# A change to a kernel

A Trainium2 kernel in raw Bass. Each change is traced through the code before it is run; then its result is given, and at the end why.

## The inputs

From the reference program:

~~~python
D_MODEL = 1024
BATCH = 1
SEQ = 512
DEPTH = 1
GRID_W = 64
NA_HEADS = 8
NA_HEAD_DIM = 64
NA_WIDTH = NA_HEADS * NA_HEAD_DIM
NA_WIN_ROWS = 8
NA_WIN_COLS = 16
DIFF_HEADS = 4
DIFF_HEAD_DIM = 64
DIFF_V_DIM = 2 * DIFF_HEAD_DIM
DIFF_QK = DIFF_HEADS * 2 * DIFF_HEAD_DIM
DIFF_WIDTH = DIFF_HEADS * DIFF_V_DIM
MIX_WIDTH = NA_WIDTH + DIFF_WIDTH
IN_WIDTH = 3 * NA_WIDTH + 2 * DIFF_QK + DIFF_WIDTH
IN_SPLITS = (NA_WIDTH, 2 * NA_WIDTH, 3 * NA_WIDTH, 3 * NA_WIDTH + DIFF_QK, 3 * NA_WIDTH + 2 * DIFF_QK)
ATTN_BLOCK = 128
T5_BUCKETS = 32
T5_MAX_DIST = 128
PEER_HEADS = 8
PEER_NKEYS = 128
PEER_N = PEER_NKEYS * PEER_NKEYS
PEER_DKEY = 256
PEER_TOPK = 16
PEER_CHUNK = 128
LN_EPS = 1e-5
DN_ALPHA = (2.0 * DEPTH) ** 0.25
DN_BETA = (8.0 * DEPTH) ** -0.25
NEG_BIG = -1e30
kernel_name = "hybrid_natten_diffattn_peer_encoder"
_drawn_inputs = setup_inputs
def setup_inputs(seed: int = 0) -> dict:
    key = jax.random.key(seed)
    ks = jax.random.split(key, 24)
    nrm = jax.random.normal
    f32 = jnp.float32
    d = D_MODEL
    return {
        "x": nrm(ks[0], (BATCH, SEQ, d), f32),
        "c": nrm(ks[1], (BATCH, d), f32),
        "w_ada": nrm(ks[2], (DEPTH, d, 6 * d), f32) * (0.2 * d ** -0.5),
        "b_ada": nrm(ks[3], (DEPTH, 6 * d), f32) * 0.01,
        "w_in": nrm(ks[4], (DEPTH, d, IN_WIDTH), f32) * d ** -0.5,
        "w_out": nrm(ks[5], (DEPTH, MIX_WIDTH, d), f32) * (MIX_WIDTH ** -0.5 * DN_BETA),
        "na_rpb": nrm(ks[6], (DEPTH, NA_HEADS, 2 * NA_WIN_ROWS - 1, 2 * NA_WIN_COLS - 1), f32) * 0.1,
        "t5_bias": nrm(ks[7], (T5_BUCKETS, DIFF_HEADS), f32) * 0.1,
        "lambda_q1": nrm(ks[8], (DEPTH, DIFF_HEAD_DIM), f32) * 0.1,
        "lambda_k1": nrm(ks[9], (DEPTH, DIFF_HEAD_DIM), f32) * 0.1,
        "lambda_q2": nrm(ks[10], (DEPTH, DIFF_HEAD_DIM), f32) * 0.1,
        "lambda_k2": nrm(ks[11], (DEPTH, DIFF_HEAD_DIM), f32) * 0.1,
        "diff_subln": 1.0 + 0.02 * nrm(ks[12], (DEPTH, DIFF_V_DIM), f32),
        "ln1_g": 1.0 + 0.02 * nrm(ks[13], (DEPTH, d), f32),
        "ln1_b": 0.02 * nrm(ks[14], (DEPTH, d), f32),
        "w_query": nrm(ks[15], (DEPTH, d, PEER_HEADS * PEER_DKEY), f32) * d ** -0.5,
        "sub_keys": nrm(ks[16], (DEPTH, 2, PEER_NKEYS, PEER_DKEY // 2), f32) * (PEER_DKEY // 2) ** -0.5,
        "expert_down": nrm(ks[17], (DEPTH, PEER_N, d), f32) * d ** -0.5,
        "expert_up": nrm(ks[18], (DEPTH, PEER_N, d), f32) * DN_BETA,
        "ln2_g": 1.0 + 0.02 * nrm(ks[19], (DEPTH, d), f32),
        "ln2_b": 0.02 * nrm(ks[20], (DEPTH, d), f32),
    }
def setup_inputs(seed=0):
    import zlib
    import numpy as np
    out = dict(_drawn_inputs(seed))
    spreads = {}
    factors = {'na_rpb': 2.71,
     'lambda_k1': 4.971,
     'lambda_q2': 5.427,
     'diff_subln': 2.797,
     'ln2_g': 2.835,
     'ln2_b': 2.949}
    for name, (base, spread) in spreads.items():
        noise = np.random.default_rng([zlib.crc32(name.encode()), seed]).standard_normal(out[name].shape)
        drawn = base * np.exp(spread * noise) if base else spread * noise
        out[name] = __import__('jax').numpy.asarray(drawn.astype(out[name].dtype))
    for name, factor in factors.items():
        out[name] = (out[name] * factor).astype(out[name].dtype)
    return out
~~~

## The kernel

This version passes the check below. Parts that the changes do not touch are left out, as marked.

~~~python
import math
from contextlib import ExitStack
import numpy as np
import concourse.bass as bass
from concourse import mybir
F32 = mybir.dt.float32
U32 = mybir.dt.uint32
ALU = mybir.AluOpType
ACT = mybir.ActivationFunctionType
AX_X = mybir.AxisListType.X
P = 128
D = 1024
SEQ = 512
TILES = SEQ // P
KB = D // P
HALF = 512
GRID_W = 64
GRID_H = SEQ // GRID_W
NA_HEADS, DH = 8, 64
WIN_ROWS, WIN_COLS = 8, 16
RPB_R, RPB_C = 2 * WIN_ROWS - 1, 2 * WIN_COLS - 1
DIFF_HEADS = 4
T5_BUCKETS, T5_MAX_DIST = 32, 128
PEER_HEADS, NKEYS, TOPK = 8, 128, 16
LN_EPS = 1e-5
ALPHA = 2.0 ** 0.25
LAMBDA_INIT = 0.8 - 0.6 * math.exp(-0.0)
NEG_BIG = -1e30
REMOVED = -3.4e38
T5_SPAN = SEQ + 3 * (P // 8)
T5_COPIES = P // GRID_H
COLS = P // GRID_H
OCTET = 8 * GRID_H
NEAR = [[0, 1, 2, 3], [2, 3, 4, 1], [4, 5, 6, 3], [4, 5, 6, 7]]
WINDOW = 4 * OCTET
NA_ROW = NA_HEADS * RPB_R * 8
BANKS, ATT_BANKS = 6, 8
WSLOTS = 5
HEADS = TILES * PEER_HEADS
SETS = HEADS * TOPK
ADA_CHUNKS, IN_CHUNKS = 12, 6
ADA_FIRST = 4
IN_ORDER = [2, 5, 3, 4, 0, 1]
STREAM = [("ada", i) for i in range(ADA_FIRST)]
for _i in range(IN_CHUNKS):
    STREAM += [("proj", IN_ORDER[_i])] + [("ada", i) for i in range(ADA_FIRST + 2 * _i, min(ADA_FIRST + 2 * _i + 2, ADA_CHUNKS))]
CHUNKS = len(STREAM)
HEAD_ORDER = [0, 1, 8, 2, 3, 9, 4, 5, 10, 6, 7, 11]
ATT = [(t, h) for t in range(TILES) for h in HEAD_ORDER]
STREAM_LOADS = [len(range(i, CHUNKS, WSLOTS)) for i in range(WSLOTS)]
NA_SLOT = 0
T5_SLOT = 3
OUT_SLOT = [2, 4]
QUERY_SLOT = [1, 0] + OUT_SLOT
PLACES = 8
QUARTER = 4
UP_LAG = QUARTER + 3
FIRST_UP = 14
def maps_of(a):
    return 1 if ATT[a][1] < NA_HEADS else 2
NA_TABLE = [0, 1, 1, 0]
NA_LOAD = [0, 1, 1, 2]
def key_blocks(a):
    return WINDOW // P if ATT[a][1] < NA_HEADS else SEQ // P
def octet_runs(t):
    near = NEAR[t]
    return [(near[0], 4, 0)] if t in (0, TILES - 1) else [(near[0], 3, 0), (near[3], 1, 3)]
FIRST_TILE = {16: [("mix_t", (0, 0)), ("mix_t", (0, 1)), ("out", (0, 0))], 17: [("out", (0, 1))],
              25: [("u_first", (0,)), ("u_first", (1,))],
              26: [("query", (0, 0, 0, 1))], 27: [("query", (0, 1, 0, 1))], 28: [("query", (0, 2, 0, 1))],
              29: [("query", (0, 3, 0, 1))], 30: [("key_scores", (0, 0))]}
LN_FIRST = {18: (0,), 19: (1,), 20: (2, 3, 4), 21: (5,), 22: (6, 7)}
CHOOSE_FIRST = {32 + i: (i // 8, 2 * (i % 8)) for i in range(16)}
def phase_a_groups():
    g = [("cols", ()), ("rpb_cols", ())]
    g += [("na_table", (j,)) for j in range(4)]
    g += [("h_act" if k % 3 == 1 else "h_dve", (k,)) for k in range(KB)]
    for n, (kind, i) in enumerate(STREAM[ADA_FIRST:]):
        g += [(kind, (n + ADA_FIRST, i, b)) for b in range(4 if kind == "proj" else 1)]
        if n == 0:
            g += [("t5_line", (s,)) for s in range(2)]
            g += [("keys_t", ())]
    for a in range(len(ATT) + 3):
        if a < len(ATT):
            g += [("scores", (a, m)) for m in range(maps_of(a))]
        if 2 <= a < len(ATT) + 2:
            g += [("probs_t", (a - 2,))]
        if a >= 3:
            g += [("values", (a - 3,))]
        g += FIRST_TILE.get(a, [])
    g += [("mix_t", (1, s)) for s in range(2)] + [("out", (1, 0))]
    g += [("u_t", (0, s)) for s in range(2)]
    g += [("query", (1, b, 0, 1)) for b in range(4)] + [("key_scores", (1, 0))]
    return g
HEAD_AT = [(t, h) for pair in range(2) for half in range(2) for t in (2 * pair, 2 * pair + 1)
           for h in range(4 * half, 4 * half + 4)]
POS_OF = {th: p for p, th in enumerate(HEAD_AT)}
FIRST_GROUPS = phase_a_groups()
SCHEDULE = [(0, 1, [("out", (1, 1))]), (14, 1, [("mix_t", (2, s)) for s in range(2)]),
            (22, 4, [("u_t", (1, s)) for s in range(2)]),
            (24, 4, [("query", (0, b, 1, 1)) for b in range(4)]), (34, 1, [("key_scores", (0, 1))]),
            (35, 4, [("query", (1, b, 1, 1)) for b in range(4)]), (45, 1, [("key_scores", (1, 1))]),
            (46, 2, [("out", (2, s)) for s in range(2)]),
            (56, 1, [("mix_t", (3, 0))]), (59, 1, [("mix_t", (3, 1))]), (62, 1, [("out", (3, s)) for s in range(2)]),
            (80, 2, [("query", (2, b, 0, 2)) for b in range(4)]), (98, 1, [("key_scores", (2, t)) for t in range(2)]),
            (100, 1, [("query", (3, b, 0, 2)) for b in range(4)]), (133, 1, [("key_scores", (3, t)) for t in range(2)]),
            (172, 1, [("u_t", (t, s)) for t in (2, 3) for s in range(2)]),
            (178, 1, [("query", (0, b, 2, 2)) for b in range(4)]), (212, 1, [("key_scores", (0, t)) for t in (2, 3)]),
            (214, 1, [("query", (1, b, 2, 2)) for b in range(4)]), (248, 1, [("key_scores", (1, t)) for t in (2, 3)]),
            (250, 1, [("query", (2, b, 2, 2)) for b in range(4)]),
            (284, 1, [("key_scores", (2, 2))]), (324, 1, [("key_scores", (2, 3))]),
            (326, 1, [("query", (3, b, 2, 2)) for b in range(4)]), (360, 1, [("key_scores", (3, t)) for t in (2, 3)])]
EVAC_AFTER = 3
LN_FROM = {1: 21, 2: 88, 3: 168}
ADD_AT = {8: (1, 0), 20: (1, 1), 60: (2, 0), 65: (2, 1), 81: (3, 0), 89: (3, 1)}
RESIDUAL_AFTER = {12: 0, 16: 1, 28: 2}
WEIGHED = [max(QUARTER * (n + 1), 13) for n in range(HEADS * QUARTER - 1)]
STEPS = {}
for _first, _rate, _groups in SCHEDULE:
    _steps = [(g, k) for g in _groups for k in (range(KB) if g[0] in ("query", "out") else (None,))]
    for _n, _step in enumerate(_steps):
        STEPS.setdefault(_first + _n // _rate, []).append(_step)
def ended_at(slot):
    return [g for g, k in STEPS.get(slot, []) if k in (None, KB - 1)]
GROUPS = FIRST_GROUPS + [g for i in range(SETS) for g in ended_at(i)]
INDEX = {g: i for i, g in enumerate(GROUPS)}
ON_DVE = ("cols", "rpb_cols", "h_dve", "ada", "scores", "values", "out")
FIRST_ATTENTION = INDEX[("scores", (0, 0))]
LAST_ATTENTION = INDEX[("values", (len(ATT) - 1,))]
def query_of(c, t):
    return next(("query", (c, 3, first, n)) for first, n in ((t, 1), (t - t % 2, 2))
                if ("query", (c, 3, first, n)) in INDEX)
def bank_at(g):
    if FIRST_ATTENTION <= g <= LAST_ATTENTION:
        return (g - FIRST_ATTENTION) % ATT_BANKS
    return g % BANKS if g < len(FIRST_GROUPS) else 4 + g % 2
def before_in_bank(g):
    return next((i for i in range(g - 1, -1, -1) if bank_at(i) == bank_at(g)), None)
def gather_order():
    order, ups = [], 0
    for at in range(SETS):
        order.append(("down", at))
        for _ in range(2):
            if at >= FIRST_UP and ups <= at - UP_LAG:
                order.append(("up", ups))
                ups += 1
    order += [("up", at) for at in range(ups, SETS)]
    return order
GATHERS = gather_order()
PLACE_OF, LAST_USE, USES = {}, {}, {}
_held = [[] for _ in range(PLACES)]
for _n, _g in enumerate(GATHERS):
    _place = _n % PLACES if _n < PLACES else min(range(PLACES), key=lambda p: GATHERS.index(_held[p][-1]))
    PLACE_OF[_g] = _place
    LAST_USE[_g] = _held[_place][-1] if _held[_place] else None
    _held[_place].append(_g)
    USES[_g] = len(_held[_place])
def at_head(a, head):
    return a[:, head * TOPK:(head + 1) * TOPK]
def evacuated(g):
    on_dve = GROUPS[g][0] in ON_DVE
    return on_dve, sum((GROUPS[i][0] in ON_DVE) == on_dve for i in range(g + 1))
FIRST_PROJ = INDEX[("proj", (STREAM.index(("proj", IN_ORDER[0])), IN_ORDER[0], 0))]
LAST_PROJ = INDEX[("proj", (STREAM.index(("proj", IN_ORDER[-1])), IN_ORDER[-1], 3))]
LAST_ADA = INDEX[("ada", (STREAM.index(("ada", ADA_CHUNKS - 1)), ADA_CHUNKS - 1, 0))]
EVAC = [evacuated(g) for g in range(len(GROUPS))]
EVACS_DVE = sum(on_dve for on_dve, _ in EVAC)
EVACS_ACT = len(EVAC) - EVACS_DVE
MAPS_BEFORE = [sum(maps_of(b) for b in range(a)) for a in range(len(ATT) + 1)]
DIFFS_BEFORE = [sum(maps_of(b) == 2 for b in range(a)) for a in range(len(ATT) + 1)]
def build(nc, x, c, w_ada, b_ada, w_in, w_out, na_rpb, t5_bias, lambda_q1, lambda_k1, lambda_q2,
          lambda_k2, diff_subln, ln1_g, ln1_b, w_query, sub_keys, expert_down, expert_up,
          ln2_g, ln2_b, na_place, t5_place, out):
    ctx = ExitStack()
    with ctx:
        def sb(name, shape, dt=F32):
            return ctx.enter_context(nc.sbuf_tensor(name, shape, dt))
        def sem(name):
            return ctx.enter_context(nc.semaphore(name))
        x_sb = sb("x_sb", [P, TILES, D])
        region_q, region_w = 16 * HALF, WSLOTS * KB * HALF
        big = sb("big", [P, region_q + region_w + 2 * D + KB * SEQ + 4096])
        at = region_q + region_w
        ln_tmp = big[:, at:at + 2 * D].rearrange("p (a d) -> p a d", a=2)
        region_h = big[:, at + 2 * D:at + 2 * D + KB * SEQ]
        misc = big[:, at + 2 * D + KB * SEQ:at + 2 * D + KB * SEQ + 4096]
        region_qw = big[:, 0:region_q + region_w]
# ... lines 188 to 210 left out
        keys_nat = region_qw[:, 6144:6144 + 2 * P].rearrange("p (a k) -> p a k", a=2)
        mix_t = region_qw[:, 7168:8192].rearrange("p (k s) -> p k s", k=KB)
        diag = region_qw[:, 0:2048].rearrange("p (r m) -> p r m", r=TOPK)
        ln1_rows = region_qw[:, 2048:4096].rearrange("p (a d) -> p a d", a=2)
        u_t = region_qw[:, 4096:6144].rearrange("p (k s) -> p k s", k=KB)
        dots = region_qw[:, 6144:6656]
        gate_arg = sb("gate_arg", [P, PEER_HEADS * TILES * TOPK])
# ... lines 218 to 239 left out
        probs_t = misc[:, 3072:4096].rearrange("p (r k s) -> p r k s", r=2, k=4)
        key_scores = misc[:, 0:2048].rearrange("p (t h n) -> p t h n", t=2, h=4)
        query_t = misc[:, 2048:3072].rearrange("p (b s) -> p b s", b=4)
        scratch = misc[:, 3072:3808]
# ... lines 244 to 266 left out
        pair = [ctx.enter_context(nc.psum_tensor(f"pair{i}", [P, D], F32)) for i in range(4)]
        bank = [pair[i // 2][:, (i % 2) * HALF:(i % 2 + 1) * HALF] for i in range(ATT_BANKS)]
        u_cur = pair[3]
        def bank_of(g):
            return spare_bank if GROUPS[g] == ("h_dve", (6,)) else bank[bank_at(g)]
        mod_ps = pair[3][:, 0:2 * KB]
        spare_bank = pair[3][:, HALF:D]
        na_scr = nc.dram_tensor("na_scr", [GRID_W * 4 * NA_ROW], F32, kind="Internal")
        t5_scr = nc.dram_tensor("t5_scr", [DIFF_HEADS * T5_COPIES * D], F32, kind="Internal")
# ... lines 276 to 291 left out
        pe_group = sem("pe_group")
        act_evac = sem("act_evac")
        dve_evac = sem("dve_evac")
        ones_set = sem("ones_set")
        consts = sem("consts")
# ... lines 297 to 334 left out
        def _(sp):
# ... lines 336 to 338 left out
            def chunk_used(n):
                kind, i = STREAM[n]
                if n < ADA_FIRST:
                    sp.wait_ge(mod_summed, 1)
                elif kind == "ada":
                    sp.wait_ge(ada_summed, i + 1)
                else:
                    sp.wait_ge(pe_group, INDEX[("proj", (n, i, 3))] + 1)
            def load_chunk(n):
                kind, i = STREAM[n]
                src = (w_ada if kind == "ada" else w_in)[0, :, i * HALF:(i + 1) * HALF]
                if n >= WSLOTS:
                    chunk_used(n - WSLOTS)
                sp.dma_start(w_slot[n % WSLOTS], src.rearrange("(k p) n -> p k n", p=P))\
                  .then_inc(w_in_slot[n % WSLOTS], 16)
# ... lines 354 to 367 left out
            def load_na_bias(i, t):
                for r in range(GRID_H):
                    sp.dma_start(na_bias[r::GRID_H, i, :, :, :].rearrange("p o h s -> p (o h) s"),
                                 bass.AP(na_scr, t * COLS * 4 * NA_ROW + (GRID_H - 1 - r) * 8,
                                         [[4 * NA_ROW, COLS], [RPB_R * 8, 4 * NA_HEADS], [1, OCTET]]))\
                      .then_inc(na_bias_in[NA_LOAD[t]], 16)
# ... lines 374 to 387 left out
            for i, slot in reversed(list(enumerate(OUT_SLOT))):
                chunk_used(last_chunk[slot])
                sp.dma_start(w_slot[slot], w_out[0, :, i * HALF:(i + 1) * HALF]
                             .rearrange("(k p) n -> p k n", p=P)).then_inc(w_in_slot[slot], 16)
            sp.wait_ge(dve_evac, EVAC[INDEX[("scores", (ATT.index((0, NA_HEADS - 1)), 0))]][1])
            for i, v in enumerate((ln1_g, ln1_b)):
                sp.dma_start(ln1_first[:, i, :], v[0].partition_broadcast(P)).then_inc(ln1_in, 16)
            sp.wait_ge(u_ready, 1)
            load_na_bias(0, 3)
            sp.wait_ge(dve_evac, EVAC[INDEX[("scores", (len(ATT) - 1, maps_of(len(ATT) - 1) - 1))]][1])
            for i, v in enumerate((ln1_g, ln1_b)):
                sp.dma_start(ln1_rows[:, i, :], v[0].partition_broadcast(P)).then_inc(ln1_in, 16)
            sp.dma_start(w_slot[QUERY_SLOT[1]], w_query[0, :, HALF:D].rearrange("(k p) n -> p k n", p=P))\
              .then_inc(w_in_slot[QUERY_SLOT[1]], 16)
            def load_query(c, last_use):
                sp.wait_ge(pe_group, INDEX[last_use] + 1)
                sp.dma_start(w_slot[QUERY_SLOT[c]], w_query[0, :, c * HALF:(c + 1) * HALF]
                             .rearrange("(k p) n -> p k n", p=P)).then_inc(w_in_slot[QUERY_SLOT[c]], 16)
# ... lines 406 to 417 left out
        def _(pool):
            steps = [0]
            def link(ins):
                steps[0] += 1
                ins.then_inc(pool_step, 1)
                pool.wait_ge(pool_step, steps[0])
# ... lines 424 to 445 left out
            def wait_for_place(gather):
                before = LAST_USE[gather]
                if before is None:
                    return
                kind, at = before
                if kind == "down":
                    pool.wait_ge(dot_done, at + 1)
                else:
                    pool.wait_ge(up_done, at + 1)
            last = len(ATT) - 1
            pool.wait_ge(dve_evac, EVAC[INDEX[("values", (last,))]][1])
            pool.wait_ge(pe_group, INDEX[("values", (last,))] + 1)
            for n, gather in enumerate(GATHERS):
# ... lines 459 to 467 left out
        def _(pe):
            def product(ps, pairs):
                last = None
                for i, (a, b) in enumerate(pairs):
                    last = nc.tensor.matmul(ps, a, b, start=(i == 0), stop=(i == len(pairs) - 1))
                return last
            def mod_columns(n):
                pe.wait_ge(ada_summed, n + 1)
                for b in range(4):
                    last = nc.tensor.matmul(mod_ps[:, 4 * n + b:4 * n + b + 1], first_sum[:, n, b * P:(b + 1) * P],
                                            ones[:, 0:1], start=True, stop=True)
                return last
            pe.wait_ge(consts, 2)
            def wait_for_bank(g):
                before = before_in_bank(g)
                if before is not None and GROUPS[g] != ("h_dve", (6,)):
                    on_dve, count = EVAC[before]
                    pe.wait_ge(dve_evac if on_dve else act_evac, count)
            def query_weights(c, first, n):
                loads = 1 if c < 2 else 2
                slot = QUERY_SLOT[c]
                pe.wait_ge(w_in_slot[slot], 16 * (STREAM_LOADS[slot] + loads))
                for t in range(first, first + n):
                    src = ("u_first", (1,)) if (c, t) == (0, 0) else ("u_t", (t, 1))
                    pe.wait_ge(act_evac, EVAC[INDEX[src]][1])
            def query_part(ps, c, b, first, n, k):
                lo = (first % 2) * P
                src = u_t[:, k, lo:lo + n * P] if (c, first) != (0, 0) else qk_t[:, k + 4 * (k // 4), P:2 * P]
                return nc.tensor.matmul(ps[:, 0:n * P], w_slot[QUERY_SLOT[c]][:, k, b * P:(b + 1) * P],
                                        src, start=(k == 0), stop=(k == KB - 1))
            def u_columns(ps, t, s):
                pe.wait_ge(u_ready, t + 1)
                for i in range(4):
                    k = 4 * s + i
                    last = nc.tensor.transpose(ps[:, i * P:(i + 1) * P], u_sb[:, t, k * P:(k + 1) * P], ident[:, :])
                return last
            def mix_columns(ps, t, s):
                pe.wait_ge(mixed_ready, t + 1)
                for i in range(4):
                    k = 4 * s + i
                    last = nc.tensor.transpose(ps[:, i * P:(i + 1) * P], mixed[:, t, k * P:(k + 1) * P], ident[:, :])
                return last
            def out_part(ps, t, s, k):
                if k == 0:
                    pe.wait_ge(act_evac, EVAC[INDEX[("mix_t", (t, 1))]][1])
                    if t == 0:
                        pe.wait_ge(w_in_slot[OUT_SLOT[s]], 16 * (STREAM_LOADS[OUT_SLOT[s]] + 1))
                src = qk_t[:, k + 4 * (k // 4), 0:P] if t == 0 else mix_t[:, k, :]
                return nc.tensor.matmul(ps[:, :], src, w_slot[OUT_SLOT[s]][:, k, :], start=(k == 0), stop=(k == KB - 1))
            def key_products(ps, c, t):
                lo = (t % 2) * P
                pe.wait_ge(act_evac, EVAC[INDEX[query_of(c, t)]][1])
                for i in range(4):
                    src = query_t[:, i, lo:lo + P] if (c, t) != (0, 0) else query_first[:, i, :]
                    last = nc.tensor.matmul(ps[:, i * P:(i + 1) * P], src, keys_t[:, i % 2, :], start=True, stop=True)
                return last
            for g, (kind, args) in enumerate(FIRST_GROUPS):
                ps = bank_of(g)
                wait_for_bank(g)
# ... lines 527 to 533 left out
                elif kind == "na_table":
                    j, = args
                    if j == 0:
                        pe.wait_ge(place_in, 16)
                        pe.wait_ge(dve_evac, EVAC[INDEX[("rpb_cols", ())]][1])
                    half, heads = j // 2, slice((j % 2) * NA_ROW // 16, (j % 2 + 1) * NA_ROW // 16)
                    rows = ps[:, 0:NA_ROW // 2].rearrange("p (m e) -> p m e", e=8)
# ... lines 541 to 564 left out
                elif kind == "proj":
                    n, which, b = args
                    if g == FIRST_PROJ:
                        pe.wait_ge(act_evac, EVAC[INDEX[("h_act", (KB - 1,))]][1])
                        pe.wait_ge(dve_evac, EVAC[INDEX[("h_dve", (KB - 2,))]][1])
                    if b == 0:
                        pe.wait_ge(w_in_slot[n % WSLOTS], 16 * (n // WSLOTS + 1))
                    w = w_slot[n % WSLOTS]
                    if which % 3 == 2:
                        last = product(ps[:, :], [(h_t[:, k, b * P:(b + 1) * P], w[:, k, :]) for k in range(KB)])
                    else:
                        last = product(ps[:, :], [(w[:, k, b * P:(b + 1) * P], h_t[:, k, :]) for k in range(KB)])
                elif kind == "scores":
                    a, m = args
                    t, h = ATT[a]
                    if h < NA_HEADS:
                        part, q_at, k_at = (h % 2) * DH, h // 2, 4 + h // 2
                    else:
                        part, q_at, k_at = m * DH, 8 + h - NA_HEADS, 12 + h - NA_HEADS
                    if g == FIRST_ATTENTION:
                        pe.wait_ge(act_evac, EVAC[LAST_PROJ][1])
                    query = qk_t[part:part + DH, q_at, t * P:(t + 1) * P]
                    if h >= NA_HEADS:
                        last = product(ps[:, :], [(query, qk_t[part:part + DH, k_at, :])])
                    else:
                        for first, n, at in octet_runs(t):
                            last = nc.tensor.matmul(ps[:, at * OCTET:(at + n) * OCTET], query,
                                                    qk_t[part:part + DH, k_at, first * OCTET:(first + n) * OCTET],
                                                    start=True, stop=True)
                elif kind == "probs_t":
                    a, = args
                    if maps_of(a) == 1:
                        pe.wait_ge(exp_done, MAPS_BEFORE[a + 1])
                    else:
                        pe.wait_ge(diff_done, DIFFS_BEFORE[a + 1])
                    src = na_probs[:, a % 3, :] if maps_of(a) == 1 else diff_probs[:, 0, :]
                    for k in range(key_blocks(a)):
                        last = nc.tensor.transpose(ps[:, k * P:(k + 1) * P], src[:, k * P:(k + 1) * P], ident[:, :])
                elif kind == "values":
                    a, = args
                    t, h = ATT[a]
                    pe.wait_ge(act_evac, EVAC[INDEX[("probs_t", (a,))]][1])
                    lo, n = (h * DH, DH) if h < NA_HEADS else (HALF + (h - NA_HEADS) * P, P)
                    if h >= NA_HEADS:
                        last = product(ps[:, 0:n], [(probs_t[:, a % 2, k, :], v_sb[:, k, lo:lo + n]) for k in range(4)])
                    elif t in (0, TILES - 1):
                        last = product(ps[:, 0:n], [(probs_t[:, a % 2, k, :], v_sb[:, NEAR[t][2 * k] // 2, lo:lo + n])
                                                    for k in range(2)])
                    else:
                        if (t, h) == (1, 0):
                            pe.wait_ge(beside_ready, 4)
                        last = product(ps[:, 0:n], [(probs_t[:, a % 2, 0, :], v_sb[:, t, lo:lo + n]),
                                                    (probs_t[:, a % 2, 1, :], v_beside[:, t - 1, lo:lo + n])])
                elif kind == "mix_t":
                    last = mix_columns(ps, *args)
                elif kind == "out":
                    for k in range(KB):
                        last = out_part(ps, *args, k)
                elif kind == "u_t":
                    last = u_columns(ps, *args)
                elif kind == "u_first":
                    last = u_columns(ps, 0, *args)
                elif kind == "query":
                    c, b, first, n = args
                    if b == 0:
                        query_weights(c, first, n)
                    for k in range(KB):
                        last = query_part(ps, c, b, first, n, k)
                elif kind == "key_scores":
                    last = key_products(ps, *args)
                last.then_inc(pe_group, 1)
                if kind == "h_dve" and args[0] == 6:
                    for n in range(ADA_FIRST):
                        last = mod_columns(n)
                    last.then_inc(mod_summed, 1)
            firsts_act = sum(not EVAC[g][0] for g in range(len(FIRST_GROUPS)))
            pe.wait_ge(act_evac, firsts_act)
            pe.wait_ge(dve_evac, sum(EVAC[g][0] for g in range(len(FIRST_GROUPS))))
            for at in range(SETS):
                t, h = HEAD_AT[at // TOPK]
                j = at % TOPK
                if t >= 2 and h == 0 and j == 0:
                    pe.wait_ge(sums_read, 2 * (t - 1))
                place = PLACE_OF["up", at]
                pe.wait_ge(diag_done, at + 1)
                pe.wait_ge(place_in_use[place], 16 * USES["up", at])
                for s in range(2):
                    last = nc.tensor.matmul(pair[t % 2][:, s * HALF:(s + 1) * HALF], diag[:, j, :],
                                            places[place][:, s * HALF:(s + 1) * HALF],
                                            start=(h == 0 and j == 0), stop=(h == PEER_HEADS - 1 and j == TOPK - 1))
                last.then_inc(up_done, 1)
                for group, k in STEPS.get(at, []):
                    kind, args = group
                    g = INDEX[group]
                    if k in (None, 0):
                        wait_for_bank(g)
                    if kind == "query":
                        if (args[1], k) == (0, 0):
                            query_weights(args[0], args[2], args[3])
                        last = query_part(bank_of(g), *args, k)
                    elif kind == "out":
                        last = out_part(bank_of(g), *args, k)
                    elif kind == "mix_t":
                        last = mix_columns(bank_of(g), *args)
                    elif kind == "u_t":
                        last = u_columns(bank_of(g), *args)
                    else:
                        last = key_products(bank_of(g), *args)
                    if k in (None, KB - 1):
                        last.then_inc(pe_group, 1)
        @block.scalar
        def _(act):
            nc.scalar.dma_start(na_place_sb, na_place).then_inc(place_in, 16)
            for r in range(GRID_H):
                nc.scalar.dma_start(x_sb[r::GRID_H, :, :], x[0, r * GRID_W:(r + 1) * GRID_W, :]
                                    .rearrange("(t p) d -> p t d", p=COLS)).then_inc(x_in, 16)
            nc.scalar.dma_start(t5_place_sb, t5_place).then_inc(t5_in, 16)
            nc.scalar.dma_start(t5_lhs, t5_bias).then_inc(t5_in, 16)
            nc.scalar.dma_start(keys_nat, sub_keys[0].rearrange("a n k -> n a k")).then_inc(keys_in, 16)
            act.wait_ge(dve_evac, EVAC[INDEX[("cols", ())]][1])
            nc.scalar.activation(c_exp, c_col, ACT.Exp, scale=-1.0).then_inc(c_exp_done, 1)
            def ln_deviation(n):
                act.wait_ge(ln_var, n + 1)
                nc.scalar.activation(ln_std[:, 0:1], mean_var[:, 1:2], ACT.Sqrt, bias=eps).then_inc(ln_dev, 1)
            def gate(head):
                act.wait_ge(idx_ready, head + 1)
                if head >= 2:
                    act.wait_ge(weight_done, (head - 1) * QUARTER)
                nc.scalar.activation(gate_exps[:, head % 2, :], at_head(gate_arg, head), ACT.Exp,
                                     accum_out=gate_sum[:, head % 2:head % 2 + 1]).then_inc(gate_done, 1)
            def expert_gelu(head, q):
                lo = q * QUARTER
                act.wait_ge(dot_done, head * TOPK + lo + QUARTER)
                nc.scalar.activation(acts[:, head % 2, lo:lo + QUARTER], at_head(dots, head)[:, lo:lo + QUARTER],
                                     ACT.Gelu).then_inc(gelu_done, 1)
            def evacuate(g):
                kind, args = GROUPS[g]
                ps = bank_of(g)
                act.wait_ge(pe_group, g + 1)
                if kind == "u_first":
                    s, = args
                    dst = qk_t[:, 8 * s:8 * s + 4, P:2 * P]
                    ps = ps.rearrange("p (k s) -> p k s", k=4)
                elif kind == "mix_t":
                    t, s = args
                    if t >= 2:
                        act.wait_ge(pe_group, INDEX[("out", (t - 1, 1))] + 1)
                    dst = qk_t[:, 8 * s:8 * s + 4, 0:P] if t == 0 else mix_t[:, 4 * s:4 * s + 4, :]
                    ps = ps.rearrange("p (k s) -> p k s", k=4)
                elif kind == "u_t":
                    t, s = args
                    lo = (t % 2) * P
                    dst = u_t[:, 4 * s:4 * s + 4, lo:lo + P]
                    ps = ps.rearrange("p (k s) -> p k s", k=4)
                elif kind == "query":
                    c, b, first, n = args
                    lo = (first % 2) * P
                    dst = query_t[:, b, lo:lo + n * P] if (c, first) != (0, 0) else query_first[:, b, :]
                    ps = ps[:, 0:n * P]
                else:
                    c, t = args
                    dst = key_scores[:, t % 2, 2 * (c % 2):2 * (c % 2) + 2, :]
                    ps = ps.rearrange("p (h n) -> p h n", h=2)
                    before = [POS_OF[t, h - 4] if c >= 2 else POS_OF[t - 2, h + 4] for h in (2 * c, 2 * c + 1)
                              if c >= 2 or t >= 2]
                    if before:
                        act.wait_ge(idx_ready, max(before) + 1)
                nc.scalar.activation(dst, ps, ACT.Copy).then_inc(act_evac, 1)
            for g, (kind, args) in enumerate(FIRST_GROUPS):
                ps = bank_of(g)
                if (kind, args) == ("mix_t", (1, 1)):
                    gate(0)
                if kind in ("u_first", "mix_t", "u_t", "query", "key_scores"):
                    evacuate(g)
                    continue
                if kind == "scores":
# ... lines 741 to 745 left out
                    else:
                        raw = diff_raw[:, m, :].rearrange("p (r o e) -> p o r e", r=GRID_H, e=8)
                        exps = diff_probs[:, m, :].rearrange("p (o r e) -> p o r e", r=GRID_H, e=8)
                    act.wait_ge(dve_evac, EVAC[g][1])
                    nc.scalar.activation(exps, raw, ACT.Exp, bias=row_min[:, slot:slot + 1], scale=-1.0,
                                         accum_out=row_sum[:, slot:slot + 1]).then_inc(exp_done, 1)
# ... lines 752 to 770 left out
                if kind == "h_act":
                    k, = args
                    act.wait_ge(mod_ready, 1)
                    nc.scalar.activation(h_t[:, k, :], ps[:, :], ACT.Identity, bias=mod_cols[:, k:k + 1],
                                         scale=mod_cols[:, KB + k:KB + k + 1]).then_inc(act_evac, 1)
                    continue
                scale = 1.0
# ... lines 778 to 804 left out
                elif kind == "probs_t":
                    a, = args
                    ps = ps[:, 0:key_blocks(a) * P]
                    dst = probs_t[:, a % 2, 0:key_blocks(a), :].rearrange("p k s -> p (k s)")
                nc.scalar.activation(dst, ps, ACT.Copy, scale=scale).then_inc(act_evac, 1)
                if (kind, args) == ("na_table", (3,)):
                    act.wait_ge(act_evac, EVAC[g][1])
                    nc.scalar.dma_start(bass.AP(na_scr, 0, [[NA_ROW, P], [P * NA_ROW, 2], [1, NA_ROW]]), na_stage)\
                      .then_inc(na_written, 16)
# ... lines 814 to 819 left out
                if (kind, args) == ("t5_line", (1,)):
                    act.wait_ge(act_evac, EVAC[g][1])
                    nc.scalar.dma_start(bass.AP(t5_scr, 0, [[D, DIFF_HEADS * T5_COPIES], [1, D]]), t5_line)\
                      .then_inc(t5_written, 16)
            def diagonals(head, q):
                act.wait_ge(weight_done, head * QUARTER + q + 1)
                for j in range(q * QUARTER, (q + 1) * QUARTER):
                    at = head * TOPK + j
                    if at >= TOPK:
                        act.wait_ge(up_done, at - TOPK + 1)
                    nc.scalar.activation(diag[:, j, :], ident[:, :], ACT.Copy,
                                         scale=weights[:, head % 2, j:j + 1]).then_inc(diag_done, 1)
                    for group in ended_at(at - EVAC_AFTER):
                        if group[0] not in ON_DVE:
                            evacuate(INDEX[group])
            def deviation(t):
                act.wait_ge(var2_ready, t + 1)
                nc.scalar.activation(rstd4[:, 0:1], mean_var[:, 1:2], ACT.Sqrt, bias=eps).then_inc(sqrt_done, 1)
            deviation_before = {}
            for n, (t, at) in enumerate(LN_FROM.items()):
                deviation_before[(at + 1) // QUARTER] = 2 * n
                deviation_before[(at + 5) // QUARTER] = 2 * n + 1
            for head in range(HEADS):
                for q in range(QUARTER):
                    if head * QUARTER + q in deviation_before:
                        ln_deviation(deviation_before[head * QUARTER + q])
                    expert_gelu(head, q)
                    diagonals(head, q)
                    if q == 2 and head + 1 < HEADS:
                        gate(head + 1)
                if head in RESIDUAL_AFTER:
# ... lines 851 to 853 left out
        def _(dve):
# ... lines 855 to 857 left out
            def link(ins):
                steps[0] += 1
                ins.then_inc(dve_step, 1)
                dve.wait_ge(dve_step, steps[0])
            def statistics(src):
                for s in range(2):
                    last = v.bn_stats(stats[:, s, :], src[:, s * HALF:(s + 1) * HALF])
                link(last)
# ... lines 866 to 888 left out
            def add_mix(t, s):
                g = INDEX[("out", (t, s))]
                if s == 0 and t < 2:
                    dve.wait_ge(ln1_in, 32 * (t + 1))
                if (t, s) == (0, 0):
                    dve.wait_ge(dve_evac, EVAC[LAST_ADA][1])
                y = ln_tmp[:, 1, s * HALF:(s + 1) * HALF]
                xs = x_sb[:, t, s * HALF:(s + 1) * HALF]
                dve.wait_ge(pe_group, g + 1)
                v.tensor_tensor(y, bank_of(g), mods[:, 0, s * HALF:(s + 1) * HALF], ALU.mult).then_inc(dve_evac, 1)
                dve.wait_ge(dve_evac, EVAC[g][1])
                link(v.scalar_tensor_tensor(out=xs, in0=xs, scalar=ALPHA, in1=y, op0=ALU.mult, op1=ALU.add))
            def rsqrt_var(width):
                norms[0] += 1
                dve.wait_ge(rstd_ready, norms[0])
            def scale_heads(t):
                rsqrt_var(DIFF_HEADS)
                o4 = mixed[:, t, HALF:D].rearrange("p (h e) -> p h e", h=DIFF_HEADS)
                for i in range(DIFF_HEADS):
                    last = v.tensor_scalar(o4[:, i, :], o4[:, i, :], rstd4[:, i:i + 1], 1.0 - LAMBDA_INIT,
                                           ALU.mult, ALU.mult)
                link(last)
                v.tensor_tensor(o4, o4, subln[:, :].unsqueeze(1).to_broadcast([P, DIFF_HEADS, P]),
                                ALU.mult).then_inc(mixed_ready, 1)
            def choose(head, step):
# ... lines 914 to 924 left out
                best_j = area[:, 720:736].bitcast(U32)
                h0, h1 = key_scores[:, t % 2, h % 4, 0:NKEYS], key_scores[:, t % 2, h % 4, NKEYS:2 * NKEYS]
                lo = 0 if step < 3 else 8
                top, where = top_v[:, :, lo:lo + 8], top_i[:, :, lo:lo + 8]
                if step == 0 and head % 2 == 0:
                    dve.wait_ge(act_evac, EVAC[INDEX[("key_scores", (h // 2, t))]][1])
                if step in (0, 3):
                    v.max(top[:, 0, :], h0)
                    link(v.max(top[:, 1, :], h1))
                elif step in (1, 4):
                    v.max_index(where[:, 0, :], top[:, 0, :], h0)
# ... lines 936 to 943 left out
                elif step == 6:
                    link(v.max(best_v[:, 0:8], cand))
                elif step == 7:
                    link(v.max_index(best_j[:, 0:8], best_v[:, 0:8], cand))
                elif step == 8:
                    link(v.match_replace(cand, best_v[:, 0:8], cand, REMOVED))
                elif step == 9:
                    link(v.max(best_v[:, 8:16], cand))
                elif step == 10:
                    link(v.max_index(best_j[:, 8:16], best_v[:, 8:16], cand))
# ... lines 954 to 975 left out
            dve.wait_ge(pe_group, g + 1)
            v.tensor_copy(cols[:, :], bank_of(g)[:, 0:3 * KB]).then_inc(dve_evac, 1)
            g = INDEX[("rpb_cols", ())]
            dve.wait_ge(ones_set, 1)
            dve.wait_ge(pe_group, g + 1)
            v.tensor_copy(rpb_t[0:RPB_C, :], bank_of(g)[0:RPB_C, 0:NA_HEADS * RPB_R]).then_inc(dve_evac, 1)
            dve.wait_ge(c_exp_done, 1)
            link(v.tensor_scalar_add(c_exp, c_exp, 1.0))
            link(v.reciprocal(c_exp, c_exp))
            link(v.tensor_tensor(c_exp, c_exp, c_col, ALU.mult))
            def sum_chunk(n):
                at = STREAM.index(("ada", n))
                dve.wait_ge(w_in_slot[at % WSLOTS], 16 * (at // WSLOTS + 1))
                if n >= ADA_FIRST + 2:
                    dve.wait_ge(dve_evac, EVAC[INDEX[("ada", (STREAM.index(("ada", n - 2)), n - 2, 0))]][1])
                acc = first_sum[:, n, :] if n < ADA_FIRST else ada_sum[:, n % 2, :]
                w = w_slot[at % WSLOTS]
# ... lines 993 to 1010 left out
            dve.wait_ge(consts, 2)
            for g, (kind, args) in enumerate(FIRST_GROUPS):
                ps = bank_of(g)
                if kind == "ada":
# ... lines 1015 to 1022 left out
                    v.scalar_tensor_tensor(out=dst, in0=ps[:, :], scalar=0.0 if part == 3 else 1.0, in1=dst,
                                           op0=ALU.add, op1=ALU.add).then_inc(dve_evac, 1)
                elif kind == "h_dve":
                    k, = args
                    dve.wait_ge(pe_group, g + 1)
                    v.tensor_scalar(h_t[:, k, :], ps[:, :], mod_cols[:, KB + k:KB + k + 1], mod_cols[:, k:k + 1],
                                    ALU.mult, ALU.add).then_inc(dve_evac, 1)
                    if k == KB - 2:
                        dve.wait_ge(rows_in, 80)
# ... lines 1032 to 1039 left out
                elif kind == "scores":
# ... lines 1041 to 1059 left out
                    v.tensor_tensor_reduce(out=dst, in0=scored, in1=bias, scale=1.0,
                                           scalar=3.0e38, op0=ALU.add, op1=ALU.min,
                                           accum_out=row_min[:, slot:slot + 1]).then_inc(dve_evac, 1)
                elif kind == "values":
                    a, = args
                    t, h = ATT[a]
                    dve.wait_ge(pe_group, g + 1)
                    if h < NA_HEADS:
                        slot = (a % 3) * 2
                        v.tensor_scalar(mixed[:, t, h * DH:(h + 1) * DH], ps[:, 0:DH], row_inv[:, slot:slot + 1],
                                        None, ALU.mult).then_inc(dve_evac, 1)
                    else:
                        lo = HALF + (h - NA_HEADS) * P
                        slot = (a % 3) * 2
                        v.tensor_scalar(mixed[:, t, lo:lo + P], ps[:, 0:P], row_inv[:, slot:slot + 1],
                                        None, ALU.mult).then_inc(dve_evac, 1)
                    if h == NA_HEADS + DIFF_HEADS - 1:
                        dve.wait_ge(dve_evac, EVAC[g][1])
                        o = mixed[:, t, HALF:D]
                        sq = ln_tmp[:, 0, 0:HALF]
                        link(v.tensor_tensor(sq, o, o, ALU.mult))
                        link(v.tensor_reduce(var4, sq.rearrange("p (h e) -> p h e", h=DIFF_HEADS), AX_X, ALU.add))
                        v.tensor_scalar_mul(var4, var4, 1.0 / P).then_inc(var_ready, 1)
                    if a == len(ATT) - 1:
                        scale_heads(t)
                    elif h == HEAD_ORDER[0] and t > 0:
                        scale_heads(t - 1)
                if kind == "scores" and args[1] == maps_of(args[0]) - 1 and args[0] >= 1:
                    finish_maps(v, dve, link, dve_evac, args[0] - 1, row_inv, row_sum, exp_done, neg_lambda, ratio, diff_probs, diff_done)
                if kind == "probs_t" and args[0] == len(ATT) - 2:
                    finish_maps(v, dve, link, dve_evac, len(ATT) - 1, row_inv, row_sum, exp_done, neg_lambda, ratio, diff_probs, diff_done)
                if kind == "out" and args[0] == 0:
                    add_mix(*args)
# ... lines 1093 to 1099 left out
            def weigh(head, q):
                k, lo = head % 2, q * QUARTER
                if q == 0:
                    dve.wait_ge(gate_done, head + 1)
                    link(v.reciprocal(gate_sum[:, k:k + 1], gate_sum[:, k:k + 1]))
                    if head >= 2:
                        dve.wait_ge(diag_done, (head - 1) * TOPK)
                dve.wait_ge(gelu_done, head * QUARTER + q + 1)
                v.scalar_tensor_tensor(out=weights[:, k, lo:lo + QUARTER], in0=gate_exps[:, k, lo:lo + QUARTER],
                                       scalar=gate_sum[:, k:k + 1], in1=acts[:, k, lo:lo + QUARTER],
                                       op0=ALU.mult, op1=ALU.mult).then_inc(weight_done, 1)
            def residual(t):
# ... lines 1112 to 1125 left out
            def finish(t):
                dve.wait_ge(sqrt_done, t + 1)
                link(v.reciprocal(rstd4[:, 1:2], rstd4[:, 0:1]))
                link(v.scalar_tensor_tensor(out=sums, in0=sums, scalar=mean_var[:, 0:1], in1=ln2_rows[:, 0, :],
                                            op0=ALU.subtract, op1=ALU.mult))
                if t > 0:
                    dve.wait_ge(stored, 16 * GRID_H * t)
                v.scalar_tensor_tensor(out=ln_tmp[:, 1, :], in0=sums, scalar=rstd4[:, 1:2], in1=ln2_rows[:, 1, :],
                                       op0=ALU.mult, op1=ALU.add).then_inc(y_ready, 1)
            for head in range(HEADS):
                t, h = HEAD_AT[head]
                if h % 4 == 0:
# ... lines 1138 to 1141 left out
                for j in range(TOPK):
# ... lines 1143 to 1145 left out
                    v.tensor_tensor_reduce(out=places[place], in0=places[place], in1=u_cur[:, :], scale=1.0,
                                           scalar=0.0, op0=ALU.mult, op1=ALU.add,
                                           accum_out=dots[:, at:at + 1]).then_inc(dot_done, 1)
                    for n in range(WEIGHED.count(at)):
                        first = WEIGHED.index(at) + n
                        weigh(first // QUARTER, first % QUARTER)
                    if 0 < head < HEADS - 1 and j < TOPK // 2:
                        choose(head + 1, 2 * j)
                        choose(head + 1, 2 * j + 1)
# ... lines 1155 to 1163 left out
                if head - 1 in RESIDUAL_AFTER:
                    finish(RESIDUAL_AFTER[head - 1])
            weigh(HEADS - 1, QUARTER - 1)
            residual(TILES - 1)
            finish(TILES - 1)
def finish_maps(v, dve, link, dve_evac, a, row_inv, row_sum, exp_done, neg_lambda, ratio, diff_probs, diff_done):
    lo = (a % 3) * 2
    n = maps_of(a)
    if a >= 3:
        dve.wait_ge(dve_evac, EVAC[INDEX[("values", (a - 3,))]][1])
    dve.wait_ge(exp_done, MAPS_BEFORE[a + 1])
    link(v.reciprocal(row_inv[:, lo:lo + n], row_sum[:, lo:lo + n]))
    if n == 2:
        link(v.scalar_tensor_tensor(out=ratio[:, lo:lo + 1], in0=row_inv[:, lo + 1:lo + 2], scalar=neg_lambda,
                                    in1=row_sum[:, lo:lo + 1], op0=ALU.mult, op1=ALU.mult))
        v.scalar_tensor_tensor(out=diff_probs[:, 0, :], in0=diff_probs[:, 1, :], scalar=ratio[:, lo:lo + 1],
                               in1=diff_probs[:, 0, :], op0=ALU.mult, op1=ALU.add).then_inc(diff_done, 1)
def na_placement():
    col = np.arange(GRID_W)
    start = np.clip(col - WIN_COLS // 2, 0, GRID_W - WIN_COLS)
    valid = (col[None] >= start[:, None]) & (col[None] < start[:, None] + WIN_COLS)
    off = np.clip(col[None] - col[:, None], -(WIN_COLS - 1), WIN_COLS - 1) + WIN_COLS - 1
    place = np.zeros((T5_BUCKETS, GRID_W, GRID_W), np.float32)
    for o in range(RPB_C):
        place[o] = (off == o) & valid
    place[RPB_C] = np.where(valid, 0.0, NEG_BIG)
    near = np.array([NEAR[i // COLS] for i in range(GRID_W)])
    place = place.reshape(T5_BUCKETS, GRID_W, 8, 8)[:, col[:, None], near, :]
    return np.ascontiguousarray(place.transpose(0, 3, 1, 2).reshape(T5_BUCKETS, 8 * 4 * GRID_W))
def t5_placement():
    rel = np.arange(D) - (SEQ - 1)
    half = T5_BUCKETS // 2
    exact = half // 2
    n = np.abs(rel)
    far = np.maximum(n, 1).astype(np.float32)
    large = exact + (np.log(far / np.float32(exact)) / np.float32(math.log(T5_MAX_DIST / exact))
                     * np.float32(half - exact)).astype(np.int32)
    bucket = np.where(rel > 0, half, 0) + np.where(n < exact, n, np.minimum(large, half - 1))
    return (bucket[None] == np.arange(T5_BUCKETS)[:, None]).astype(np.float32)
_INS = ["x", "c", "w_ada", "b_ada", "w_in", "w_out", "na_rpb", "t5_bias", "lambda_q1", "lambda_k1",
        "lambda_q2", "lambda_k2", "diff_subln", "ln1_g", "ln1_b", "w_query", "sub_keys", "expert_down",
        "expert_up", "ln2_g", "ln2_b"]
def kernel(**inputs):
# ... lines 1207 to 1213 left out
    for name, a in given.items():
        arrays[f"in_{name}"] = a
        args.append(nc.dram_tensor(f"in_{name}", a.shape, mybir.dt.from_np(a.dtype), kind="ExternalInput").ap())
    args.append(nc.dram_tensor("out_x", (1, SEQ, D), F32, kind="ExternalOutput").ap())
# ... lines 1218 to 1221 left out
~~~

## The check

Each version is built for the chip and then run in the instruction-level simulator with its race detector on. The run must end, and the outputs must be finite and agree with the reference within bounds. A version can fail by a data race, a semaphore race, a deadlock, NaN or inf, wrong values, a read of memory that it has not written, or a refusal by the build. The simulator fills memory that was never written with NaN and refuses most reads of bytes that still belong to an earlier tile. The race detector takes semaphore waits and drains, with what follows from them, as order. Queue order serves between TensorE's matmuls and transposes, except in the row-tile case below; on another engine it does not order a compute instruction's write after an earlier compute instruction's read, whatever the distance. It also counts as data races, when nothing orders them, two engines on one PSUM bank and 32-partition quadrant, reads included; two matmuls from different row tiles of one tiling mode into one bank and quadrant; and two Pool instructions in which different Q7 cores both read or both write the same 16 partitions, the cores being counted from each operand's start partition. A wait on an engine's compute instruction covers its earlier compute instructions. Most reads of SBUF or PSUM bytes last written under another tensor's name are refused, padding included.

## Change 1, to the kernel above

~~~diff
--- before.py
+++ after.py
@@ -55,7 +55,7 @@
 PLACES = 8
 QUARTER = 4
 UP_LAG = QUARTER + 3
-FIRST_UP = 14
+FIRST_UP = UP_LAG
 def maps_of(a):
     return 1 if ATT[a][1] < NA_HEADS else 2
 NA_TABLE = [0, 1, 1, 0]
@@ -88,15 +88,15 @@
         if a >= 3:
             g += [("values", (a - 3,))]
         g += FIRST_TILE.get(a, [])
-    g += [("mix_t", (1, s)) for s in range(2)] + [("out", (1, 0))]
-    g += [("u_t", (0, s)) for s in range(2)]
-    g += [("query", (1, b, 0, 1)) for b in range(4)] + [("key_scores", (1, 0))]
+    g += [("mix_t", (1, s)) for s in range(2)] + [("u_t", (0, s)) for s in range(2)]
+    g += [("query", (1, b, 0, 1)) for b in range(2)] + [("out", (1, 0))]
     return g
 HEAD_AT = [(t, h) for pair in range(2) for half in range(2) for t in (2 * pair, 2 * pair + 1)
            for h in range(4 * half, 4 * half + 4)]
 POS_OF = {th: p for p, th in enumerate(HEAD_AT)}
 FIRST_GROUPS = phase_a_groups()
-SCHEDULE = [(0, 1, [("out", (1, 1))]), (14, 1, [("mix_t", (2, s)) for s in range(2)]),
+SCHEDULE = [(0, 8, [("query", (1, b, 0, 1)) for b in (2, 3)]), (5, 1, [("key_scores", (1, 0))]),
+            (4, 1, [("out", (1, 1))]), (14, 1, [("mix_t", (2, s)) for s in range(2)]),
             (22, 4, [("u_t", (1, s)) for s in range(2)]),
             (24, 4, [("query", (0, b, 1, 1)) for b in range(4)]), (34, 1, [("key_scores", (0, 1))]),
             (35, 4, [("query", (1, b, 1, 1)) for b in range(4)]), (45, 1, [("key_scores", (1, 1))]),
@@ -114,7 +114,7 @@
 LN_FROM = {1: 21, 2: 88, 3: 168}
 ADD_AT = {8: (1, 0), 20: (1, 1), 60: (2, 0), 65: (2, 1), 81: (3, 0), 89: (3, 1)}
 RESIDUAL_AFTER = {12: 0, 16: 1, 28: 2}
-WEIGHED = [max(QUARTER * (n + 1), 13) for n in range(HEADS * QUARTER - 1)]
+WEIGHED = [QUARTER * (n + 1) for n in range(HEADS * QUARTER - 1)]
 STEPS = {}
 for _first, _rate, _groups in SCHEDULE:
     _steps = [(g, k) for g in _groups for k in (range(KB) if g[0] in ("query", "out") else (None,))]
@@ -637,9 +637,10 @@
                     for n in range(ADA_FIRST):
                         last = mod_columns(n)
                     last.then_inc(mod_summed, 1)
-            firsts_act = sum(not EVAC[g][0] for g in range(len(FIRST_GROUPS)))
-            pe.wait_ge(act_evac, firsts_act)
-            pe.wait_ge(dve_evac, sum(EVAC[g][0] for g in range(len(FIRST_GROUPS))))
+            for g in range(len(FIRST_GROUPS) - BANKS, len(FIRST_GROUPS)):
+                if bank_at(g) < 4:
+                    on_dve, count = EVAC[g]
+                    pe.wait_ge(dve_evac if on_dve else act_evac, count)
             for at in range(SETS):
                 t, h = HEAD_AT[at // TOPK]
                 j = at % TOPK
~~~

### Trace

**Step 1. The hunks.**
- `FIRST_UP` goes from 14 to 7. It alters `GATHERS`, `PLACE_OF`, `LAST_USE`, `USES` and the waits on `place_in_use`, `dot_done` and `up_done`.
- The tail of `phase_a_groups` becomes mix_t(1,0..1), u_t(0,0..1), query(1,0..1), out(1,0). This touches indices, banks, `u_t` and `query_t`.
- `SCHEDULE` gains query(1,2..3) at slots 0 and 1 and key_scores(1,0) at slot 5. out(1,1) moves to slots 4..11.
- `WEIGHED` loses its floor of 13.
- PE's wait for every first group becomes a wait for late groups in banks 0 to 3.

**Step 2. Indices and banks.** Before attention there are 2+4+8+32+3 = 49 groups. Attention holds 64 scores, 48 probs_t, 48 values and 11 first-tile groups, so it spans 49..219. The tail by `g % BANKS`:
- mix_t 220 and 221 take banks 4 and 5.
- u_t 222 and 223 take banks 0 and 1.
- query(1,0) 224 and query(1,1) 225 take banks 2 and 3.
- out(1,0) 226 takes bank 4.

`len(FIRST_GROUPS)` is 227. In the slots, by `4 + g % 2`, query(1,2) is 227 in bank 5, query(1,3) is 228 in bank 4, key_scores(1,0) is 229 in bank 5, and out(1,1) is 230 in bank 4. mix_t(2,0) is 231 in bank 5. In the old code out(1,1) was also 230, so everything later keeps its index and bank.

**Step 3. Does completion order match `INDEX`?** Slot 0 runs all eight k of query(1,2), and slot 1 those of query(1,3). In slot 5 the key_scores step comes before out's k=1, because its entry precedes out's in `SCHEDULE`. The groups end at 0, 1, 5 and 11, which is 227, 228, 229, 230. `pe_group` counts agree. ACT evacuates `ended_at(at - EVAC_AFTER)` at 3, 4 and 8, also in index order.

**Step 4. Is the shortened PE wait enough for the up products?** The loop covers g = 221..226 and keeps 222..225, all on ACT. The last count covers the earlier ACT reads. Older users of banks 0..3 are attention groups 217 (probs_t), 218 and 219 (values) and 212. `wait_for_bank` of 222, 223, 224 and 225 waited for each of them. So `pair[0]` and `pair[1]` have no reader left when the first up matmul starts. Banks 4 and 5 are guarded per group, since slots call `wait_for_bank` when `k in (None, 0)`.

**Step 5. Bank 4 at slot 1.** query(1,3) waits for group 226, out(1,0), which DVE evacuates. `ADD_AT` puts that at 8; the lines that use the table are left out. Can DVE reach 8 while PE stands at slot 1?
- DVE's weigh(0,0) at 4 needs `gelu_done` 1, and ACT needs only `dot_done` 4.
- At 8, weigh(0,1) needs `gelu_done` 2. ACT must first finish diagonals(0,0), which evacuates 227 at j=3.
- Group 227 needs PE slot 0 only: diag 0, gather up 0, and bank 5's predecessor 221.

PE reaches this before its stall at slot 1. Whichever side of weigh the add stands in iteration 8, neither needs slot 1, so no cycle forms.

**Step 6. Gathers and places.** The order is d0..d7, u0, d8, u1, d9 and so on. At each at the second inner trip fails `ups <= at - UP_LAG`. The least-recent choice makes gather n reuse the place of n-8:
- u0 takes place 0 and waits `dot_done` 1.
- d8 takes place 1 and waits `dot_done` 2.
- u3 takes place 6, d11 place 7.
- u4 takes place 0 again and waits `up_done` 1.

From there u_n waits for u_(n-4), and d_n for d_(n-4) from 12 on. DVE at k therefore needs up k-12. At 12 it needs up 0, whose diagonal rests on weigh(0,0) at 4. At 20, u12 needs up 8, whose weight is given at 12. The remaining ups are appended at the end. `USES` waits are full multiples of 16, and each reuse of a place follows its consumer, so two DMAs never share a count in flight.

**Step 7. Weighing.** `WEIGHED` is 4, 8, 12, 16, ..., 508, 127 entries, and the last quarter is weighed after the loop. The gelu of quarter n needs dots up to 4n+3, and the weigh comes at 4n+4. gate(0) is issued at mix_t(1,1), before the weighing loop. For diag 4..7, ACT waits `weight_done` 2 from DVE at 8, then evacuates 228 after diag 4 once PE finishes slot 1.

**Step 8. Slots 4 and 5.** out(1,1) starts in bank 4 after 228 is read, which ACT does after diag 4. key_scores(1,0) uses bank 5, waits for 227's evacuation, and `key_products` waits for `query_of(1, 0)`, which resolves to query(1,3,0,1). Bank 5 is not the bank of the open out accumulation, so its `start` clears none of that group's bits; the Trainium skill's PSUM page confines the clearing to one bank. ACT evacuates 229 after diag 8, enabled at DVE 12. Its `before` list is empty for c=1, t=0.

**Step 9. Is key_scores(1,0) too late for choose?** `CHOOSE_FIRST` covers heads 0 and 1. In the printed loop head 2 is chosen from at=16, with the wait on key_scores(1,0) at step 0. Iteration 12 precedes it, so the evacuation can run. Parts of choose are left out, but the wait is printed.

**Step 10. Slots 14 and 15.** mix_t(2,1) in bank 4 waits for DVE's evacuation of 230 at 20. DVE 20 needs weigh(1,0), hence expert_gelu(1,0), issued before diagonals(1,0); ACT blocks on mix_t(2,1) only at 18. add_mix(1,1) needs slot 11, whose diagonal follows weigh at 12. Nothing circles. The overwrite of `mix_t` by tile 2 waits for `INDEX[("out", (1, 1))] + 1`.

**Step 11. Memory of the moved groups.** u_t(0) is written at 4096..6143 of the region, where `qk_t` rows 8..11 lie if that tensor fills it. Its PE readers precede `pe_group` 223. ACT's diag writes at 0..2047 may now run beside out(1,0), which reads `mix_t` at 7168 and up and a weight slot: disjoint. query(1,0) has the `w_in_slot` and u_t(0,1) waits, and b=2, 3 inherit them on PE. Its write to `query_t` follows PE's bank-2 wait for values 219, so DVE's attention evacuations are behind it. `query_t` for tile 0 is read at slot 5 and its columns are next rewritten by the query group starting at slot 80. u_t(1) goes to the other half. Some aliases in the omitted lines cannot be checked.

**Step 12. Weighing up.** No printed line leaves an access unordered or a cycle closed. The riskiest new access is query(1,3) into bank 4 while out(1,0) awaits DVE; `wait_for_bank(g)` at k=0 closes it, and its liveness holds because weigh(0,1) needs only PE slot 0. Next is the first up product, closed by the waits for 222..225. The forecast is a pass, with the remaining doubt in the omitted DVE lines and aliases.

Verdict before the run: it passes the check (chance of passing: 87 in 100).

### Result

The version passed the check. It also gave the right result on a Trainium2 chip.

## Why change 1 passed

A near version deadlocked:

~~~text
DeadlockException: Deadlock detected!
simulate(): machine quiescent with 18 timeline(s) still parked — deadlock:
  core 0 I-10949: parked on SemWait { wait: SyncWait { sync_type: semaphore, id: 161, ant_name: Some("gelu_done"), wait_mode: sem_ge_imm, wait_value: Some(2), wait_reg: None }, receive_overhead_ns: 7 }
  core 0 I-144: parked on SemWait { wait: SyncWait { sync_type: semaphore, id: 120, ant_name: Some("pe_group"), wait_mode: sem_ge_imm, wait_value: Some(250), wait_reg: None }, receive_overhead_ns: 0 }
[cut]
~~~

From that version to this one:

~~~diff
--- before.py
+++ after.py
@@ -638,7 +638,8 @@
                         last = mod_columns(n)
                     last.then_inc(mod_summed, 1)
-            firsts_act = sum(not EVAC[g][0] for g in range(len(FIRST_GROUPS)))
-            pe.wait_ge(act_evac, firsts_act)
-            pe.wait_ge(dve_evac, sum(EVAC[g][0] for g in range(len(FIRST_GROUPS))))
+            for g in range(len(FIRST_GROUPS) - BANKS, len(FIRST_GROUPS)):
+                if bank_at(g) < 4:
+                    on_dve, count = EVAC[g]
+                    pe.wait_ge(dve_evac if on_dve else act_evac, count)
             for at in range(SETS):
                 t, h = HEAD_AT[at // TOPK]
~~~

The easiest place to break was the start of the slot loop. The last first group is now `("out", (1, 0))`, index 226. DVE evacuates it only at `ADD_AT` 8, inside the expert loop.

The near version made PE wait for every DVE evacuation of the first groups before any slot. With the floor of 13 gone from `WEIGHED`, DVE runs weigh(0,1) at 8, which waits `gelu_done` 2. ACT gives that only after diagonals(0,0). At j=3 these evacuate query(1,2), which waits `pe_group` 228, a count from PE's slot 0.

The message prints DVE's likely wait, `gelu_done` 2. The wait for `pe_group` 250 equals index 249, out(3,0), plus one. It is likely SP's wait for a weight slot, a consequence. ACT's and PE's waits are cut from the message.

Here `if bank_at(g) < 4:` skips 226, which is in bank 4, and keeps 222 to 225, all on ACT. PE runs slot 0. Bank 4 stays guarded by `wait_for_bank(g)` at slot 1. In the starting kernel the floor of 13 let the add at 8 come before any weigh. The rule comes from the code: a wait must not need work that stands behind it in a cycle.

The trace in hindsight. Step 5 decided it: weigh(0,1) needs ACT past 227, which needs only PE slot 0. Step 4 supplied the other half, the safety of banks 0 to 3 under the shorter wait. No step that bears on the verdict is false. Step 6 puts one rule too widely: for the last seven ups, 505 to 511, which are appended at the end, the gather eight places back is no longer `u_(n-4)`, so `u_n` does not wait for it there, but their waits name gathers that come earlier in the order and close no cycle. The recount gives 49 groups before attention, 227 first groups, `pe_group` 250 for out(3,0), and 127 entries in `WEIGHED`, as the trace's numbering implies. Step 5 left the order of add and weigh open because those lines are left out; the near version's `gelu_done` 2 makes weigh first likely. Steps 9 and 11 leaned partly on left-out choose lines and aliases; the passing run settles those doubts for the simulator, and the chip gave the right result.

To carry over. When a group whose evacuation happens inside a later loop is moved before that loop, check every blanket wait at the loop's entry: the awaited evacuation must not depend, through another engine, on the loop's own first slot.
